# A change to a kernel

A Trainium2 kernel in raw Bass. Each change is traced through the code before it is run; then its result is given, and at the end why.

## The inputs

From the reference program:

~~~python
D_MODEL = 1024
BATCH = 1
SEQ = 256
DEPTH = 2
GRID_W = 64
CTX_LEN = 256
N_EVEN = (DEPTH + 1) // 2
N_ODD = DEPTH // 2
N_MOD = 6
A_HEAD_DIM = 64
A_WIDTH = D_MODEL // 2
A_HEADS = A_WIDTH // A_HEAD_DIM
DECAY_RANK = 64
ICLR_RANK = 64
GATE_RANK = 128
DECAY_SCALE = math.exp(-0.5)
GN_EPS = 64e-5
A_PROJ = 3 * A_WIDTH + 2 * DECAY_RANK + 2 * ICLR_RANK + GATE_RANK
A_SPLITS = (A_WIDTH, 2 * A_WIDTH, 3 * A_WIDTH,
            3 * A_WIDTH + DECAY_RANK, 3 * A_WIDTH + 2 * DECAY_RANK,
            3 * A_WIDTH + 2 * DECAY_RANK + ICLR_RANK, 3 * A_WIDTH + 2 * DECAY_RANK + 2 * ICLR_RANK)
B_WIDTH = D_MODEL // 2
B_BLOCK_DIM = 64
B_BLOCKS = B_WIDTH // B_BLOCK_DIM
CONV_W = 4
LRU_C = 8.0
EVEN_PROJ = A_PROJ + 2 * B_WIDTH
EVEN_MIX = A_WIDTH + B_WIDTH
C_QK_DIM = 64
C_V_DIM = 2 * C_QK_DIM
C_HEADS = D_MODEL // C_V_DIM
C_WIDTH = C_HEADS * C_V_DIM
Q_BLOCK = 128
ROPE_BASE = 10000.0
N_KEYS = 128
N_EXPERTS = N_KEYS * N_KEYS
PEER_HEADS = 8
PEER_QDIM = 256
~~~

The reference program's inputs, by name, type and shape:

~~~text
x: float32 [1, 256, 1024]
c: float32 [1, 1024]
ctx: float32 [1, 256, 1024]
c_ctx: float32 [1024]
w_mod: float32 [2, 1024, 6144]
b_mod: float32 [2, 6144]
even_w_in: float32 [1, 1024, 2944]
even_mu: float32 [1, 1920]
even_w_out: float32 [1, 1024, 1024]
rwkv_w0: float32 [1, 2, 512]
rwkv_w_up: float32 [1, 2, 64, 512]
rwkv_a0: float32 [1, 2, 512]
rwkv_a_up: float32 [1, 2, 64, 512]
rwkv_g_up: float32 [1, 128, 512]
rwkv_k_k: float32 [1, 512]
rwkv_k_a: float32 [1, 512]
rwkv_r_k: float32 [1, 8, 64]
rwkv_ln_w: float32 [1, 512]
rwkv_ln_b: float32 [1, 512]
lru_conv_w: float32 [1, 4, 512]
lru_conv_b: float32 [1, 512]
lru_wa: float32 [1, 2, 8, 64, 64]
lru_ba: float32 [1, 2, 512]
lru_wx: float32 [1, 2, 8, 64, 64]
lru_bx: float32 [1, 2, 512]
lru_lam: float32 [1, 2, 512]
attn_w_qkv: float32 [1, 1024, 3072]
attn_q_g: float32 [1, 64]
attn_k_g: float32 [1, 64]
attn_lam_q1: float32 [1, 64]
attn_lam_k1: float32 [1, 64]
attn_lam_q2: float32 [1, 64]
attn_lam_k2: float32 [1, 64]
attn_sub_g: float32 [1, 128]
attn_w_o: float32 [1, 1024, 1024]
peer_w_q: float32 [2, 1024, 2048]
peer_keys: float32 [2, 2, 128, 128]
peer_u: float32 [2, 16384, 1024]
peer_v: float32 [2, 16384, 1024]
~~~

## The kernel

This version passes the check below. Parts that the changes do not touch are left out, as marked.

~~~python
import math
from contextlib import ExitStack
import numpy as np
import concourse.bass as bass
from concourse import mybir
F32 = mybir.dt.float32
U32 = mybir.dt.uint32
ALU = mybir.AluOpType
ACT = mybir.ActivationFunctionType
AX = mybir.AxisListType.X
P = 128
D = 1024
KD = D // P
TILES = 4
TOK = TILES * P
SEG = TOK // 2
HEADS = 8
HD = 64
AW = HEADS * HD
PAIRS = AW // P
# ... lines 21 to 33 left out
LEVELS = 7
N_EXPERTS = 16384
TOPK = 16
# ... lines 37 to 40 left out
class Chain:
    def __init__(self, eng, sem):
        self.eng, self.sem, self.n = eng, sem, 0
    def __call__(self, ins):
        ins.then_inc(self.sem, 1)
        self.n = self.n + 1
        self.eng.wait_ge(self.sem, self.n)
class Phase:
    made = 0
    def __init__(self, nc, psum=True):
        self.nc, self.stack, self.handles = nc, ExitStack(), []
        Phase.made += 1
        if psum:
            self.ps = self.stack.enter_context(nc.psum_tensor(f"psum_{Phase.made}", [P, 8, 512], F32))
    def sb(self, name, shape, dt=F32):
        return self.stack.enter_context(self.nc.sbuf_tensor(f"{name}_{Phase.made}", shape, dt))
    def sems(self, *names):
        new = [self.nc.alloc_semaphore(f"{n}_{Phase.made}") for n in names]
        self.handles += new
        return new
    def __enter__(self):
        return self
    def __exit__(self, *why):
        if why[0] is None and self.handles:
            self.nc.clear_and_free_semaphores(self.handles)
            self.nc.all_engine_barrier()
        return self.stack.__exit__(*why)
def constants():
    i = np.arange(P)
# ... lines 70 to 78 stand in the diff
    for n in range(LEVELS):
        b = 1 << n
        low = ((t // (2 * b)) == (j // (2 * b))) & ((t // b) % 2 == 1) & ((j // b) % 2 == 0)
        lev[:, 0, n], lev[:, 1, n] = low, low.T
    inv = ROPE_BASE ** (-np.arange(16) / 16.0)
    n = np.arange(SEG)
    tab = np.zeros((SEG, 2, 2, 2, 16), np.float32)
    for axis, pos in enumerate((n // 64, n % 64)):
        ang = (pos[:, None].astype(np.float32) * inv[None].astype(np.float32)).astype(np.float64)
        tab[:, 0, axis] = np.cos(ang)[:, None]
        tab[:, 1, axis, 0], tab[:, 1, axis, 1] = -np.sin(ang), np.sin(ang)
    f = np.float32
    return {
        "c_ident": np.eye(P, dtype=f),
        "c_sel": (t % 32 == np.arange(2)[None]).astype(f),
        "c_tri": tri.astype(f),
        "c_ends": np.ascontiguousarray(ends.astype(f)),
        "c_seen": seen.astype(f),
        "c_level": lev,
        "c_blocks": ((t // HD) == (j // HD)).astype(f),
        "c_iota": np.tile(np.arange(TOPK, dtype=f), (P, 1)),
        "c_rope": np.ascontiguousarray(tab.reshape(2, P, 2, 64).transpose(1, 0, 2, 3)),
    }
def modulation(nc, a, ident, X, scol, sel, z, zT, wring, spare, modcol, load_next):
    HALVES, RING = 2 * FIRST_CHUNKS, MOD_RING
    TURN = 4
    with Phase(nc) as ph:
# ... lines 106 to 112 left out
        ps = ph.ps
        c_in, sel_in, b_in, scol_zero, scol_done, tanh_done, half_done, silu_done, part_mm, acc_done, sums_mm, row_done, col_mm, col_done = ph.sems(
            "c_in", "sel_in", "b_in", "scol_zero", "scol_done", "tanh_done", "half_done", "silu_done", "part_mm", "acc_done", "sums_mm", "row_done", "col_mm", "col_done")
        ss_done, mean_done, std_done, root_done, z_done, tr_mm, ev_done, zt_done = ph.sems(
            "ss_done", "mean_done", "std_done", "root_done", "z_done", "tr_mm", "ev_done", "zt_done")
        w_in = ph.sems(*[f"wmod0_in{i}" for i in range(RING)])
        with nc.Block() as block:
# ... lines 120 to 133 left out
            def _(act):
                act.wait_ge(c_in, 16)
                nc.scalar.activation(ctanh[:], cin[:], ACT.Tanh, scale=0.5).then_inc(tanh_done, 1)
                for t in range(TILES):
                    nc.scalar.activation(z[:, t], X[:, t], ACT.Square, accum_out=ss[:, t:t + 1]).then_inc(ss_done, 1)
                act.wait_ge(mean_done, 1)
                nc.scalar.activation(ss[:], ss[:], ACT.Sqrt).then_inc(std_done, 1)
                for g in range(2 * TILES):
                    act.wait_ge(tr_mm, g + 1)
                    t, half = g // 2, 4 * (g % 2)
                    nc.scalar.activation(zT[:, half:half + 4, t * P:(t + 1) * P],
                                         ps[:, TURN + g % 4].rearrange("p (c t) -> p c t", c=4), ACT.Copy).then_inc(ev_done, 1)
                for n in range(FIRST_CHUNKS):
                    act.wait_ge(part_mm, 2 * n + 2)
                    if n >= 2:
                        act.wait_ge(sums_mm, n - 1)
                    nc.scalar.activation(acc[:, n % 2], ps[:, n % 2], ACT.Copy).then_inc(acc_done, 1)
# ... lines 151 to 153 left out
            def _(dve):
# ... lines 155 to 167 left out
                for t in range(TILES):
                    nc.vector.tensor_scalar(z[:, t], X[:, t], ss[:, t:t + 1], None, ALU.mult).then_inc(z_done, 1)
                dve.wait_ge(b_in, 32)
                for n in range(FIRST_CHUNKS):
                    dve.wait_ge(sums_mm, n + 1)
# ... lines 173 to 181 left out
            def _(pe):
                for g in range(2 * TILES):
# ... lines 184 to 190 left out
                    m.then_inc(tr_mm, 1)
                def add_groups(n):
# ... lines 193 to 195 left out
                    nc.tensor.matmul(ps[0:2, 2 + n % 2], sel[:], acc[:, n % 2], start=True, stop=True).then_inc(sums_mm, 1)
# ... lines 197 to 236 left out
        nc.tensor.matmul(bank, ident, rhs, start=True, stop=True)
# ... lines 238 to 244 left out
def normalise(nc, ident, X, mod, modcol, zT, z, load_next):
    BANK = lambda k, seg: 4 * seg + k // 2
    with Phase(nc) as ph:
        ss = ph.sb("ss", [P, TILES])
        row = ph.sb("row", [2, 2 * D])
        ps = ph.ps
        row_in, ss_done, mean_done, std_done, root_done, z_done, tr_mm, col_mm, col_done = ph.sems(
            "row_in", "ss_done", "mean_done", "std_done", "root_done", "z_done", "tr_mm", "col_mm", "col_done")
        source = lambda k, seg: ps[:, BANK(k, seg), (k % 2) * SEG:(k % 2) * SEG + SEG]
        with nc.Block() as block:
# ... lines 255 to 259 left out
            def _(act):
                for t in range(2):
                    nc.scalar.activation(z[:, t], X[:, t], ACT.Square, accum_out=ss[:, t:t + 1]).then_inc(ss_done, 1)
# ... lines 263 to 265 left out
                for seg in range(2):
                    act.wait_ge(tr_mm, seg + 1)
                    shift_scale_act(nc, modcol, 1, zT, source, (0, 1, 4, 5), (seg,))
            @block.vector
            def _(dve):
                for t in range(2, TILES):
                    nc.vector.tensor_tensor_reduce(z[:, t], X[:, t], X[:, t], 1.0, 0.0, ALU.mult, ALU.add, ss[:, t:t + 1]).then_inc(ss_done, 1)
# ... lines 273 to 277 left out
                for t in range(TILES):
                    nc.vector.tensor_scalar(z[:, t], X[:, t], ss[:, t:t + 1], None, ALU.mult).then_inc(z_done, 1)
# ... lines 280 to 283 left out
                for seg in range(2):
                    dve.wait_ge(tr_mm, seg + 1)
                    shift_scale_dve(nc, modcol, 1, zT, source, (2, 3, 6, 7), (seg,))
            @block.tensor
            def _(pe):
# ... lines 289 to 291 left out
                for t in range(TILES):
# ... lines 293 to 298 left out
                    if t % 2:
                        m.then_inc(tr_mm, 1)
def project_even(nc, a, ident, zT, paR, rkv, kk, low, xb, gateF, wmod, wmod_in, wring, w_in, gw, gcol, gate_in):
# ... lines 302 to 306 left out
    with Phase(nc) as ph:
# ... lines 308 to 314 left out
        ps = ph.ps
        turn_mm, turned, ss_done, std_done = ph.sems("turn_mm", "turned", "ss_done", "std_done")
        c_in, mm_done, evac_done, pad_used, own, zero_done = ph.sems(
            "c_in", "mm_done", "evac_done", "pad_used", "prj_dve", "zero_done")
        with nc.Block() as block:
# ... lines 320 to 351 left out
            def _(act):
                act.wait_ge(zero_done, 1)
                for c in range(IN_CHUNKS):
                    act.wait_ge(mm_done, c + 1)
                    if c < PADDED:
# ... lines 357 to 359 left out
                        nc.scalar.activation(pads[:, c % PADS, :, 2:2 + SEG], bank, ACT.Copy).then_inc(evac_done, 1)
# ... lines 361 to 363 left out
                    for g in TURNED.get(c, ()):
                        act.wait_ge(turn_mm, g + 1)
                        nc.scalar.activation(rkv[:, g % 3, g // 3], ps[:, 6 + g % 2], ACT.Copy).then_inc(turned, 1)
# ... lines 367 to 413 left out
def rglru(nc, a, xb, gateF, yT, mod, scol, sel, wmod, wmod_in, rows, row_out, gw, gcol, gate_in):
    with Phase(nc) as ph:
# ... lines 416 to 428 left out
        ps = ph.ps
        scol_zero, scol_ready, part_mm, acc_done, sums_mm, row_done = ph.sems(
            "scol_zero", "scol_ready", "part_mm", "acc_done", "sums_mm", "row_done")
        b_in = ph.sems(*[f"brow_in{i}" for i in range(SLOTS)])
# ... lines 433 to 435 left out
        spx, spe, spl, gate_mm, th_done, la_done, a_done, v_done, m_done, ix_done, own = ph.sems(
            "sp_abs", "sp_exp", "sp_ln", "gate_mm", "th_done", "la_done", "a_done", "v_done",
            "m_done", "ix_done", "lru_dve")
        with nc.Block() as block:
# ... lines 440 to 459 left out
            def _(pe):
                def add_groups(n):
# ... lines 462 to 464 left out
                    nc.tensor.matmul(ps[0:2, 6 + n % 2], sel[:], acc[:, n % 2], start=True, stop=True).then_inc(sums_mm, 1)
# ... lines 466 to 489 left out
            def _(act):
                act.wait_ge(spx, 1)
                nc.scalar.activation(sp_a[:], sp_a[:], ACT.Exp, scale=-1.0).then_inc(spe, 1)
# ... lines 493 to 501 left out
                def copy_part(n):
                    act.wait_ge(part_mm, 2 * n + 2)
                    if n >= 2:
                        act.wait_ge(sums_mm, n - 1)
                    nc.scalar.activation(acc[:, n % 2], ps[:, 4 + n % 2], ACT.Copy).then_inc(acc_done, 1)
                gates(0)
                for u in range(8):
# ... lines 509 to 513 left out
                    nc.scalar.activation(aa[:, u], la[:, u % 2], ACT.Exp).then_inc(a_done, 1)
                    nc.scalar.activation(tn[:, u % 2, 0], la[:, u % 2], ACT.Tanh, scale=-1.0).then_inc(a_done, 1)
                    nc.scalar.activation(tn[:, u % 2, 1], la[:, u % 2], ACT.Exp, scale=2.0).then_inc(a_done, 1)
# ... lines 517 to 525 left out
            def _(dve):
# ... lines 527 to 561 left out
                def mod_row(n):
                    dve.wait_ge(sums_mm, n + 1)
# ... lines 564 to 581 left out
                    scan(u)
def rwkv_scan(nc, a, ident, low, rkv, kk, O, KT, rows_out):
    UNITS = [(0, 0), (1, 1), (0, 1), (1, 0), (0, 2), (1, 3), (0, 3), (1, 2)]
    NU = len(UNITS)
    seen_tile = {}
# ... lines 587 to 593 stand in the diff
        blocks = ph.sb("blocks", [P, P])
        k_a = ph.sb("k_a", [P, AW])
        up = ph.sb("up", [P, 2, 2, AW])
        lr = ph.sb("lr", [P, 2, 2, TOK])
        lw = ph.sb("lw", [P, AW])
        na = ph.sb("na", [P, AW])
        t1 = ph.sb("t1", [P, AW])
        ex = ph.sb("ex", [P, 3, AW])
        qt = ph.sb("qt", [P, AW])
        rb = ph.sb("rb", [P, AW])
        qb = ph.sb("qb", [P, 2, HEADS, 2, HD])
# ... lines 605 to 610 left out
        NE2 = ph.sb("NE", [P, 2, HEADS, 2, P])
        BF = ph.sb("BF", [P, HEADS, 2, P])
        T = ph.sb("T", [P, HEADS, P])
        TT = ph.sb("TT", [P, HEADS, P])
        X = ph.sb("X", [P, HEADS, P])
        WU = ph.sb("WU", [P, 2, AW])
        W, U = WU[:, 0], WU[:, 1]
        RpF = X
        GT = low[:, WD].rearrange("p (a t) -> p a t", a=PAIRS)
        H = low[:, AD, 0:PAIRS * HD].rearrange("p (a v) -> p a v", a=PAIRS)
# ... lines 621 to 632 stand in the diff
        pair_at = lambda h: slice(P * (h // 2), P * (h // 2) + P)
        heads_of = lambda i: (4 * (i // 2) + i % 2, 4 * (i // 2) + i % 2 + 2)
# ... lines 635 to 640 stand in the diff
        with nc.Block() as block:
            @block.sync
            def _(sp):
                sp.dma_start(up[:], a["up"]).then_inc(up_in, 16)
                for dst, src in ((tri[:], a["c_tri"]), (k_a[:], a["rows"][:, 1]), (ends_w[:], a["c_ends"]), (seen[:], a["c_seen"]),
                                 (level[:], a["c_level"]), (blocks[:], a["c_blocks"])):
# ... lines 647 to 650 left out
            def _(pe):
                def lora(n):
                    d, t = UNITS[n]
                    if n >= 1:
                        pe.wait_ge(bv_done, n)
                        pe.wait_ge(seen_done, 8 * n - 6)
                    for g in range(2):
                        nc.tensor.matmul(ps[:, 6 + g], lr[:, g, d, t * P:(t + 1) * P], up[:, g, d],
                                         start=True, stop=True).then_inc(lora_mm, 1)
                def sums(n):
# ... lines 661 to 668 stand in the diff
                        pe.wait_ge(exp_done, 3 * n + 3)
                        for p in range(PAIRS):
                            m = nc.tensor.matmul(ps[:, 7, 2 * p:2 * p + 2], lw[:, p * P:(p + 1) * P], ends_w[:, d], start=True, stop=True)
                        m.then_inc(ends_mm, 1)
                    operands = ((qt, q_done), (rb, rb_done), (bn[:, n % 2], bn_done), (kb[:, n % 2], kb_done))
                    for i in part:
# ... lines 675 to 677 left out
                        if i >= 2:
                            pe.wait_ge(tr_done, 4 * n + i - 1)
# ... lines 680 to 682 left out
                        m.then_inc(tr_mm, 1)
# ... lines 684 to 690 left out
                def scores_ae(n, pair):
                    if pair < 2:
                        pe.wait_ge(tr_done, 4 * n + 4)
                    scores(n, bF, AE_BANKS, ae_mm, pair)
# ... lines 695 to 702 left out
                for n, (d, t) in enumerate(UNITS):
                    b = n % 2
                    NE = NE2[:, b]
                    if n == 0:
                        scores_ae(n, 0)
                        scores_ae(n, 1)
                    if n >= 1:
# ... lines 710 to 728 stand in the diff
                        for g in range(2):
                            if g == 1 and n + 1 < NU:
                                if lv == SUMS_AT:
                                    sums(n + 1)
                                if lv in TURN_AT:
# ... lines 734 to 751 stand in the diff
                                m = nc.tensor.matmul(ps[:, 6, cols(h)], BF[:, h, 0], rkv[:, 2, t, cols(h)], start=True, stop=True)
                            m.then_inc(bv_mm, 1)
                        for g in range(2):
                            if lv == LORA_AT and g == 1 and n + 1 < NU:
                                lora(n + 1)
                            pe.wait_ge(x_done, 2 * ((LEVELS - 1) * n + lv - 1) + g + 1)
                            if lv < LEVELS - 1:
                                pe.wait_ge(tv_done, 2 * ((LEVELS - 2) * n + lv - 1) + g + 1)
                            else:
                                pe.wait_ge(tt_done, 2 * n + g + 1)
                            for h in range(4 * g, 4 * g + 4):
                                if lv < LEVELS - 1:
                                    m = nc.tensor.matmul(ps[:, 2 + g, (h % 4) * P:(h % 4) * P + P], TT[:, h], X[:, h], start=True, stop=True)
                                else:
                                    m = nc.tensor.matmul(ps[from_[d], 2 + g, cols(h)], X[into[d], h, 0:HD], TT[into[d], h, into[d]],
                                                         start=True, stop=True)
                            m.then_inc(y_mm, 1)
                    pe.wait_ge(y_done, 2 * LEVELS * (n + 1))
                    pe.wait_ge(qb_done, n + 1)
                    for h in range(HEADS):
                        m = nc.tensor.matmul(ps[:, h // 4, (h % 4) * P:(h % 4) * P + P], TT[:, h],
                                             qb[:, b, h].rearrange("p x d -> p (x d)"), start=True, stop=True)
                    m.then_inc(wu_mm, 1)
# ... lines 775 to 777 left out
                    pe.wait_ge(wu_low, n + 1)
                    pe.wait_ge(wu_high, n + 1)
                    for h in range(HEADS):
                        m = nc.tensor.matmul(ps[half(h), 2, pair_at(h)], W[:, cols(h)], NE[:, h, 1], start=True, stop=True)
                    m.then_inc(r_mm, 1)
                    for p in range(PAIRS):
                        pc = slice(p * P, p * P + P)
# ... lines 785 to 787 left out
                    m.then_inc(g_mm, 1)
                    pe.wait_ge(s0_done, n + 1)
                    pe.wait_ge(r_done, n + 1)
                    for p in range(PAIRS):
                        if p == PAIRS // 2:
                            pe.wait_ge(g_done, 2 * n + 1)
                            for q in range(PAIRS):
                                m = nc.tensor.matmul(ps[:, 0, q * HD:q * HD + HD], GT[:, q], S0[:, q], start=True, stop=True)
# ... lines 796 to 799 left out
                        for h in two:
                            nc.tensor.matmul(ps[half(h), 1, pair_at(h)], U[:, cols(h)], NE[:, h, 1], start=False, stop=False)
                        for h in two:
                            m = nc.tensor.matmul(ps[half(h), 1, pair_at(h)], S0[half(h), p], RpF[half(h), p], start=False, stop=True)
                    m.then_inc(o_mm, 1)
            @block.scalar
            def _(act):
# ... lines 807 to 813 stand in the diff
                    nc.scalar.activation(lw[:], ps[:, 6], ACT.Tanh, scale=0.5).then_inc(lora_th, 1)
                    act.wait_ge(lora_mm, 2 * n + 2)
                    nc.scalar.activation(na[:], ps[:, 7], ACT.Tanh, scale=0.5).then_inc(lora_th, 1)
# ... lines 817 to 827 stand in the diff
                        act.wait_ge(ends_mm, n + 1)
                        nc.scalar.activation(ends[:, b], ps[:, 7, 0:2 * PAIRS].rearrange("p (a b) -> p a b", b=2), ACT.Exp).then_inc(ends_done, 1)
                    for i in part:
                        act.wait_ge(tr_mm, 4 * n + i + 1)
                        if i < 2:
                            nc.scalar.activation(qrF[:, b, :, i], ps[:, 6 + i].rearrange("p (a t) -> p a t", a=PAIRS), ACT.Copy).then_inc(tr_done, 1)
                            continue
                        nc.scalar.activation((bF, kF)[i - 2][:, b], ps[:, 4 + i].rearrange("p (a t) -> p a t", a=PAIRS),
                                             ACT.Copy).then_inc(tr_done, 1)
                act.wait_ge(lr0_zero, 1)
                act.wait_ge(lr1_zero, 1)
                for d in range(2):
                    rows = slice(HD * d, HD * d + HD)
                    nc.scalar.activation(lr[rows, 0, d], low[rows, WD], ACT.Tanh).then_inc(pre_done, 1)
                    nc.scalar.activation(lr[rows, 1, d], low[rows, AD], ACT.Copy).then_inc(pre_done, 1)
# ... lines 843 to 845 left out
                for n, (d, t) in enumerate(UNITS):
                    for lv in range(1, LEVELS):
                        for g in range(2):
                            if g == 1 and n + 1 < NU:
                                if lv == SUMS_AT:
# ... lines 851 to 868 stand in the diff
                        if lv == LORA_AT and n + 1 < NU:
                            lora(n + 1)
                    act.wait_ge(wu_mm, n + 1)
                    nc.scalar.activation(wu_heads(0), wu_bank(0), ACT.Copy).then_inc(wu_low, 1)
            @block.gpsimd
            def _(pool):
                step = Chain(pool, pool_own)
                tt = nc.gpsimd.tensor_tensor
                split = lambda x: x.rearrange("p (h d) -> p h d", h=HEADS)
                def prepare(n):
# ... lines 879 to 882 left out
                    nc.gpsimd.tensor_scalar(lw[:], lw[:], -0.5 * DECAY_SCALE, -0.5 * DECAY_SCALE, ALU.mult, ALU.add).then_inc(lw_done, 1)
                    nc.gpsimd.tensor_scalar(na[:], na[:], -0.5, -0.5, ALU.mult, ALU.add).then_inc(na_done, 1)
                    pool.wait_ge(na_done, n + 1)
                    if n == 0:
                        step(tt(bn[:, b], na[:], kk[:, t], ALU.mult))
                        pool.wait_ge(exp_done, 3)
                        tt(bn[:, b], bn[:, b], ex[:, 1], ALU.mult).then_inc(bn_done, 1)
                        tt(qb[:, b, :, 0], split(kk[:, t]), split(ex[:, 2]), ALU.mult).then_inc(qb_done, 1)
# ... lines 891 to 895 left out
                    step(tt(t1[:], k, t1[:], ALU.subtract))
# ... lines 897 to 901 left out
                    pool.wait_ge(exp_done, 3 * n + 3)
                    if n >= 2:
                        pool.wait_ge(o_mm, n - 1)
                    if n >= 1:
                        pool.wait_ge(tr_mm, 4 * n)
                    tt(qt[:], kk[:, t], ex[:, 2], ALU.mult).then_inc(q_done, 1)
                    tt(rb[:], r, ex[:, 0], ALU.mult).then_inc(rb_done, 1)
                    tt(bn[:, b], na[:], ex[:, 1], ALU.mult).then_inc(bn_done, 1)
                    tt(kb[:, b], t1[:], ex[:, 1], ALU.mult).then_inc(kb_done, 1)
                    tt(qb[:, b, :, 0], split(kk[:, t]), split(ex[:, 2]), ALU.mult).then_inc(qb_done, 1)
                    pool.wait_ge(kb_done, n + 1)
                step(nc.gpsimd.memset(lr[:, :, 0], 0.0))
                nc.gpsimd.memset(lr[HD:HD + 1, :, 0], 1.0).then_inc(lr0_zero, 1)
                pool.wait_ge(lr0_zero, 1)
                nc.gpsimd.memset(S[:], 0.0).then_inc(state_zero, 1)
                pool.wait_ge(state_zero, 1)
                pool.wait_ge(c_in, 16 * 6)
# ... lines 919 to 925 stand in the diff
                        prepare(n + 1)
            @block.vector
            def _(dve):
                step = Chain(dve, dve_own)
# ... lines 930 to 933 left out
                dve.wait_ge(state_zero, 1)
                d, t = UNITS[0]
                dve.wait_ge(na_done, 1)
                step(nc.vector.tensor_scalar(t1[:], na[:], 1.0, None, ALU.add))
# ... lines 938 to 943 stand in the diff
                tt(kb[:, 0], t1[:], ex[:, 1], ALU.mult).then_inc(kb_done, 1)
                step(nc.vector.tensor_copy(KT[:, t], t1[:]))
                def masked(dst, bank, n, i):
                    h = heads_of(i)[0]
                    nc.vector.tensor_tensor(dst[:, h:h + 3:2].rearrange("p h a t -> p h (a t)"),
                                            ps[:, bank].rearrange("p (h t) -> p h t", h=2),
                                            seen[:, UNITS[n][0]].unsqueeze(1).broadcast_to([P, 2, 2 * P]), ALU.mult).then_inc(seen_done, 1)
                def masked_ne(n, i):
                    dve.wait_ge(ae_mm, 4 * n + i + 1)
                    masked(NE2[:, n % 2], AE_BANKS[i], n, i)
                def masked_bf(n, i):
                    dve.wait_ge(bf_mm, 4 * n + i + 1)
                    masked(BF, BF_BANKS[i], n, i)
# ... lines 957 to 986 stand in the diff
                            if lv < LEVELS - 1:
# ... lines 988 to 993 stand in the diff
                                                      ).then_inc(y_done, 1)
                    mid = ends[:, b, :, 0:1].broadcast_to([P, PAIRS, HD])
                    tail = ends[:, b, :, 1:2].broadcast_to([P, PAIRS, HD])
                    dve.wait_ge(ends_done, n + 1)
                    nc.vector.tensor_tensor(S0[:], S[:, d], mid, ALU.mult).then_inc(s0_done, 1)
                    dve.wait_ge(wu_mm, n + 1)
                    nc.vector.tensor_copy(wu_heads(1), wu_bank(1)).then_inc(wu_high, 1)
                    dve.wait_ge(r_mm, n + 1)
                    dve.wait_ge(x_done, 2 * (LEVELS - 1) * (n + 1))
                    nc.vector.tensor_tensor(RpF[:, 0:PAIRS], ps[:, 2].rearrange("p (a t) -> p a t", a=PAIRS),
                                            qrF[:, b, :, 1], ALU.add).then_inc(r_done, 1)
                    dve.wait_ge(g_mm, n + 1)
                    step(nc.vector.tensor_tensor(GT, ps[:, 4].rearrange("p (a t) -> p a t", a=PAIRS),
                                                 blocks[:].unsqueeze(1).broadcast_to([P, PAIRS, P]), ALU.mult))
                    nc.vector.tensor_tensor(GT, GT, ident[:].unsqueeze(1).broadcast_to([P, PAIRS, P]), ALU.add).then_inc(g_done, 1)
                    for e in range(2):
                        rows = slice(HD * e, HD * e + HD)
                        ins = nc.vector.tensor_copy(H[rows], ps[rows, 5].rearrange("p (a e v) -> p a e v", a=PAIRS, e=2)[:, :, e])
                        if e == 0:
                            step(ins)
                    ins.then_inc(g_done, 1)
                    if n + 1 < NU:
# ... lines 1016 to 1027 left out
def rwkv_finish(nc, a, ident, low, rkv, O, KT, yT, mod, scol, sel):
    with Phase(nc) as ph:
# ... lines 1030 to 1043 left out
        wmod_in = ph.sems(*[f"wnext_in{i}" for i in range(HALVES)])
        scol_zero, scol_ready, o_read, part_mm, acc_done, rsum_mm, rsum_done, row_done, b_in, rows_out, row_own = ph.sems(
            "scol_zero", "scol_ready", "o_read", "part_mm", "acc_done", "rsum_mm", "rsum_done", "row_done", "b_in", "rows_out", "row_own")
        ps = ph.ps
        shift_in, sq_done, sum_done, gt_done = ph.sems("shift_in", "sq_done", "sum_done", "gt_done")
        c_in, th_done, sg_done, o_mm, g_mm, var_done, std_done, rk_done, bonus_done, tr_mm, ev_done, own, pool_own = ph.sems(
# ... lines 1050 to 1055 left out
        with nc.Block() as block:
# ... lines 1057 to 1070 left out
            def _(act):
# ... lines 1072 to 1074 left out
                for c in range(4):
                    act.wait_ge(g_mm, c + 1)
                    nc.scalar.activation(gT[:, c], ps[:, c], ACT.Copy).then_inc(gt_done, 1)
                act.wait_ge(var_done, 1)
                nc.scalar.activation(st[:], st[:], ACT.Sqrt).then_inc(std_done, 1)
                for n in range(FIRST_CHUNKS):
# ... lines 1081 to 1083 left out
                    nc.scalar.activation(acc[:, n % 2], ps[:, 4 + n % 2], ACT.Copy).then_inc(acc_done, 1)
                    act.wait_ge(rsum_mm, n + 1)
                    nc.scalar.activation(row_[:, n], ps[0:2, 6 + n % 2], ACT.Copy).then_inc(rsum_done, 1)
# ... lines 1087 to 1101 left out
            def _(dve):
# ... lines 1103 to 1112 left out
                tt(heads(O[:]), heads(ps[:, 4:8]), wide(st), ALU.subtract).then_inc(o_read, 1)
                dve.wait_ge(sq_done, 1)
                step(nc.vector.tensor_reduce(stat(st), heads(sq[:]), AX, ALU.add))
                nc.vector.tensor_scalar(st[:], st[:], 1.0 / HD, GN_EPS, ALU.mult, ALU.add).then_inc(var_done, 1)
# ... lines 1117 to 1130 left out
                for c in range(4):
                    dve.wait_ge(tr_mm, c + 1)
# ... lines 1133 to 1135 left out
            def _(pe):
# ... lines 1137 to 1142 left out
                for c in range(4):
                    nc.tensor.matmul(ps[:, c], g_up[:, c * P:(c + 1) * P], sg[:], start=True, stop=True).then_inc(g_mm, 1)
# ... lines 1145 to 1158 left out
                for c in range(4):
# ... lines 1160 to 1162 left out
                    m.then_inc(tr_mm, 1)
def out_and_experts(nc, a, layer, ident, tiles, weight, yT, X, mod):
# ... lines 1165 to 1173 left out
    NU = len(tiles) * HEADS
# ... lines 1175 to 1179 left out
    with Phase(nc) as ph:
# ... lines 1181 to 1209 left out
        ex = ph.sb("ex", [P, TOPK])
# ... lines 1211 to 1218 left out
        ps = ph.ps
        q_mm, q_done, s_mm, s_done = ph.sems("q_mm", "q_done", "s_mm", "s_done")
        k_in, wf_in, wq0_in, wq1_in, g2_in = ph.sems("k_in", "wf_in", "wq0_in", "wq1_in", "g2_in")
        g1_in, bc_in = ph.sems("g1_first", "g1_second"), ph.sems("bc_first", "bc_second")
        wq_in = (wq0_in, wq1_in)
        w_in = ph.sems(*[f"wout_in{k}" for k in range(KD)])
        proj_mm, ps_read, x_done, ss_done, mean_done, std_done, h_done, tr_mm, ev_done, table_done, out_own = ph.sems(
            "proj_mm", "ps_read", "x_done", "ss_done", "mean_done", "std_done", "h_done", "tr_mm", "ev_done", "table_done", "out_own")
        (c_in, routed, max_done, exp_done, dot_done, gelu_done, diag_done, mm_done, out_done, h_ready, added, route_own, unit_own,
         tile_own, pad_done) = ph.sems(
            "c_in", "routed", "max_done", "exp_done", "dot_done", "gelu_done", "diag_done", "mm_done", "out_done", "h_ready", "added",
            "route_own", "unit_own", "tile_own", "pad_done")
        row_in = ph.sems(*[f"row_in{i}" for i in range(RING)])
        pooled_done, = ph.sems("pooled_done")
# ... lines 1233 to 1243 left out
        with nc.Block() as block:
            @block.sync
            def _(sp):
# ... lines 1247 to 1259 left out
                sp.wait_ge(x_done, NT)
# ... lines 1261 to 1281 left out
            def _(act):
                by_head = scores[:, 0:HEADS * NT].rearrange("p (t h) s n -> p t h s n", h=HEADS)
                def copy_query(slot, m, t0):
# ... lines 1285 to 1287 left out
                    nc.scalar.activation(qT[:, m, t0 * P:N], q_bank(m)[:, t0 * P:N], ACT.Copy).then_inc(q_done, 1)
                def copy_scores(slot, m, t0):
                    act.wait_ge(s_mm, slot * 2 + m + 1)
                    head = slot - HEADS if t0 else slot
                    nc.scalar.activation(by_head[:, t0:NT, bass.ds(head, 1), m],
                                         s_bank(m)[:, t0 * P:N].rearrange("p (t h n) -> p t h n", t=NT - t0, h=1),
                                         ACT.Copy).then_inc(s_done, 1)
                def unit(n, slot, t0=0):
                    for j in range(TOPK):
                        if j == EXP_AT:
                            act.wait_ge(max_done, n + 2)
                            nc.scalar.activation(ex[:], best[:], ACT.Exp, bias=nmax[:], accum_out=total[:]).then_inc(exp_done, 1)
# ... lines 1300 to 1305 left out
                def next_h(i):
                    nc.scalar.activation(hcur[:].unsqueeze(1), h[:, bass.ds(i, 1)], ACT.Copy).then_inc(h_ready, 1)
# ... lines 1308 to 1483 left out
            def _(dve):
# ... lines 1485 to 1488 left out
                def route_part(step, n, part, scored=None):
                    flat = cand[:].rearrange("p i j -> p (i j)")
# ... lines 1491 to 1629 left out
        ps = ph.ps
# ... lines 1631 to 1714 left out
def attention(nc, a, ident, qk, v, oT, mod, mod_acc):
    NU = 2 * HEADS
    SCALE = HD ** -0.5
    DEEP, TURN, OUT = 3, 6, 7
    with Phase(nc) as ph:
# ... lines 1720 to 1740 left out
        ps = ph.ps
        ones_done, late_mm, late_done, lb_in, late_out = ph.sems("ones_done", "late_mm", "late_done", "lb_in", "late_out")
        c_in, ls_done, lam_exp, tr_mm, tr_done, s_mm, max_done, exp_done, a_done, at_mm, at_done, pv_mm, sq_done, o_done, var_done, std_done, on_done, ot_mm, ot_done, own = ph.sems(
# ... lines 1744 to 1901 left out
def build(nc, a, out):
    mod = nc.dram_tensor("modulation_rows", [2, 2, 6 * D], F32, kind="Internal").ap()
    with ExitStack() as ctx:
        def sb(stack, name, shape):
            return stack.enter_context(nc.sbuf_tensor(name, shape, F32))
        ident = sb(ctx, "ident", [P, P])
        X = sb(ctx, "X", [P, TILES, D])
# ... lines 1909 to 2027 left out
def kernel(**inputs):
# ... lines 2029 to 2031 left out
    ins = arrays({k: np.asarray(x) for k, x in inputs.items()})
# ... lines 2033 to 2037 left out
~~~

## The check

Each version is built for the chip and then run in the instruction-level simulator with its race detector on. The run must end, and the outputs must be finite and agree with the reference within bounds. A version can fail by a data race, a semaphore race, a deadlock, NaN or inf, wrong values, a read of memory that it has not written, or a refusal by the build. The simulator fills memory that was never written with NaN and refuses most reads of bytes that still belong to an earlier tile.

## Change 1, to the kernel above

~~~diff
--- before.py
+++ after.py
@@ -70,9 +70,7 @@
     t, j = i[:, None], i[None, :]
     half = P // 2
     centre = [(t < half) * 1.0, (t >= half) * 1.0]
-    incl = [(t <= j) * 1.0 - centre[0], (t >= j) * 1.0 - centre[1]]
-    excl = [(t < j) * 1.0 - centre[0], (t > j) * 1.0 - centre[1]]
-    tri = np.stack([np.stack([a, b], 1) for a, b in zip(incl, excl)], 1)
+    tri = np.stack([(t <= j) * 1.0 - centre[0], (t >= j) * 1.0 - centre[1]], 1)
     ends = np.stack([np.stack([centre[0], centre[1]], 1)[:, :, 0], np.stack([centre[1], centre[0]], 1)[:, :, 0]], 1)
     seen = np.stack([np.concatenate([t < j, t <= j], 1), np.concatenate([t > j, t >= j], 1)], 1)
     lev = np.zeros((P, 2, LEVELS, P), np.uint32)
@@ -587,7 +585,7 @@
     for n, (_, t) in enumerate(UNITS):
         seen_tile.setdefault(t, n)
     with Phase(nc) as ph:
-        tri = ph.sb("tri", [P, 2, 2, P])
+        tri = ph.sb("tri", [P, 2, P])
         ends_w = ph.sb("ends_w", [P, 2, 2])
         seen = ph.sb("seen", [P, 2, 2 * P])
         level = ph.sb("level", [P, 2, LEVELS, P], U32)
@@ -621,12 +619,13 @@
         S = ph.sb("S", [P, 2, PAIRS, HD])
         S0 = ph.sb("S0", [P, PAIRS, HD])
         ps = ph.ps
+        sub_done, = ph.sems("sub_done")
         (up_in, c_in, lr0_zero, lr1_zero, state_zero, pre_done, lora_mm, lora_th, lw_done, na_done, sums_mm, exp_done, ends_mm, ends_done, q_done, rb_done, bn_done, kb_done, qb_done,
-         tr_mm, tr_done, pool_own, dve_own, ae_mm, bf_mm, seen_done, bv_mm, bv_done, init_done, x_mm, x_done, tt_mm, tt_done, tv_done, y_mm, y_done,
+         tr_mm, tr_done, pool_own, dve_own, ae_mm, bf_mm, seen_done, bv_mm, bv_done, init_done, x_mm, x_done, tt_done, tv_done, y_mm, y_done,
          wu_mm, wu_low, wu_high, r_mm, r_done, g_mm, g_done, s0_done, s_mm, s_done, o_mm, o_done) = ph.sems(
             "up_in", "c_in", "lr0_zero", "lr1_zero", "state_zero", "pre_done", "lora_mm", "lora_th", "lw_done", "na_done", "sums_mm", "exp_done", "ends_mm", "ends_done", "q_done", "rb_done",
             "bn_done", "kb_done", "qb_done", "tr_mm", "tr_done", "rwkv_pool", "rwkv_dve", "ae_mm", "bf_mm", "seen_done", "bv_mm", "bv_done",
-            "init_done", "x_mm", "x_done", "tt_mm", "tt_done", "tv_done", "y_mm", "y_done", "wu_mm", "wu_low", "wu_high", "r_mm", "r_done", "g_mm",
+            "init_done", "x_mm", "x_done", "tt_done", "tv_done", "y_mm", "y_done", "wu_mm", "wu_low", "wu_high", "r_mm", "r_done", "g_mm",
             "g_done", "s0_done", "s_mm", "s_done", "o_mm", "o_done")
         half = lambda h: slice(HD * (h % 2), HD * (h % 2) + HD)
         cols = lambda h: slice(HD * h, HD * h + HD)
@@ -635,6 +634,7 @@
         from_, into = (slice(0, HD), slice(HD, P)), (slice(HD, P), slice(0, HD))
         place = lambda h: (h % 4) // 2 * 256
         AE_BANKS, BF_BANKS = (6, 7, 4, 5), (0, 1, 2, 3)
+        x_bank = lambda lv, g: (4 if lv == 1 else 0) + g
         wu_heads = lambda g: WU[:, :, g * AW // 2:(g + 1) * AW // 2].rearrange("p x (h d) -> p h x d", h=4)
         wu_bank = lambda g: ps[:, g].rearrange("p (h x d) -> p h x d", h=4, x=2)
         LORA_AT, SUMS_AT, TURN_AT = 1, 3, {4: (0, 1), 5: (2,), 6: (3,)}
@@ -661,8 +661,7 @@
                     d, t = UNITS[n]
                     pe.wait_ge(lora_th, 2 * n + 2)
                     pe.wait_ge(lw_done, n + 1)
-                    for g in range(2):
-                        nc.tensor.matmul(ps[:, 6 + g], tri[:, d, g], lw[:], start=True, stop=True).then_inc(sums_mm, 1)
+                    nc.tensor.matmul(ps[:, 6], tri[:, d], lw[:], start=True, stop=True).then_inc(sums_mm, 1)
                 def turn(n, part):
                     d, t = UNITS[n]
                     if 0 in part:
@@ -710,19 +709,12 @@
                         pe.wait_ge(g_done, 2 * n)
                     scores_ae(n, 2)
                     scores_ae(n, 3)
-                    def first_turn(g):
-                        pe.wait_ge(seen_done, 8 * n + 2 * g + 2)
-                        for h in range(4 * g, 4 * g + 4):
-                            m = nc.tensor.transpose(ps[:, 6 + g, (h % 4) * P:(h % 4) * P + P], NE[:, h, 0], ident[:])
-                        m.then_inc(x_mm, 1)
-                    first_turn(0)
                     if n >= 1:
                         pe.wait_ge(s_done, n)
                         pe.wait_ge(r_done, n)
                         pe.wait_ge(o_done, n)
                     scores(n, kF, BF_BANKS, bf_mm, 0)
                     scores(n, kF, BF_BANKS, bf_mm, 1)
-                    first_turn(1)
                     scores(n, kF, BF_BANKS, bf_mm, 2)
                     scores(n, kF, BF_BANKS, bf_mm, 3)
                     for lv in range(1, LEVELS):
@@ -734,18 +726,14 @@
                                     turn(n + 1, TURN_AT[lv])
                             pe.wait_ge(y_done, 2 * (LEVELS * n + lv - 1) + g + 1)
                             if lv == 1:
-                                pe.wait_ge(seen_done, 8 * n + 5 + g)
+                                pe.wait_ge(seen_done, 8 * n + 4)
                             for h in range(4 * g, 4 * g + 4):
                                 if lv == LEVELS - 1:
                                     m = nc.tensor.matmul(ps[into[d], g, cols(h)], NE[from_[d], h, 0, into[d]], T[from_[d], h, from_[d]],
                                                          start=True, stop=True)
                                 else:
-                                    m = nc.tensor.matmul(ps[:, g, (h % 4) * P:(h % 4) * P + P], NE[:, h, 0], T[:, h], start=True, stop=True)
+                                    m = nc.tensor.matmul(ps[:, x_bank(lv, g), (h % 4) * P:(h % 4) * P + P], NE[:, h, 0], T[:, h], start=True, stop=True)
                             m.then_inc(x_mm, 1)
-                            if lv == LEVELS - 1:
-                                for h in range(4 * g, 4 * g + 4):
-                                    m = nc.tensor.transpose(ps[:, 4 + g, (h % 4) * P:(h % 4) * P + P], T[:, h], ident[:])
-                                m.then_inc(tt_mm, 1)
                         if lv == 1:
                             pe.wait_ge(seen_done, 8 * n + 8)
                             for h in range(HEADS):
@@ -807,7 +795,7 @@
                 def lora(n):
                     act.wait_ge(lora_mm, 2 * n + 1)
                     if n >= 1:
-                        act.wait_ge(sums_mm, 2 * n)
+                        act.wait_ge(sums_mm, n)
                         act.wait_ge(ends_mm, n)
                         act.wait_ge(kb_done, n)
                         act.wait_ge(bn_done, n)
@@ -817,11 +805,11 @@
                 def sums(n):
                     if n >= 1:
                         act.wait_ge(qb_done, n)
-                    act.wait_ge(sums_mm, 2 * n + 1)
+                    act.wait_ge(sums_mm, n + 1)
                     nc.scalar.activation(ex[:, 0], ps[:, 6], ACT.Exp).then_inc(exp_done, 1)
                     nc.scalar.activation(ex[:, 1], ps[:, 6], ACT.Exp, scale=-1.0).then_inc(exp_done, 1)
-                    act.wait_ge(sums_mm, 2 * n + 2)
-                    nc.scalar.activation(ex[:, 2], ps[:, 7], ACT.Exp).then_inc(exp_done, 1)
+                    act.wait_ge(sub_done, n + 1)
+                    nc.scalar.activation(ex[:, 2], ex[:, 2], ACT.Exp).then_inc(exp_done, 1)
                 def turn(n, part):
                     b = n % 2
                     if 0 in part:
@@ -851,18 +839,14 @@
                                     sums(n + 1)
                                 if lv in TURN_AT:
                                     turn(n + 1, TURN_AT[lv])
-                            act.wait_ge(x_mm, 2 * (LEVELS * n + lv) + g + 1)
+                            act.wait_ge(x_mm, 2 * ((LEVELS - 1) * n + lv - 1) + g + 1)
                             if lv < LEVELS - 1:
-                                nc.scalar.activation(X[:, 4 * g:4 * g + 4], ps[:, g].rearrange("p (h t) -> p h t", h=4),
+                                nc.scalar.activation(X[:, 4 * g:4 * g + 4], ps[:, x_bank(lv, g)].rearrange("p (h t) -> p h t", h=4),
                                                      ACT.Copy).then_inc(x_done, 1)
                             else:
                                 nc.scalar.activation(X[into[d], 4 * g:4 * g + 4, 0:HD],
                                                      ps[into[d], g, 4 * HD * g:4 * HD * g + 4 * HD].rearrange("p (h t) -> p h t", h=4),
                                                      ACT.Copy).then_inc(x_done, 1)
-                            if lv == LEVELS - 1:
-                                act.wait_ge(tt_mm, 2 * n + g + 1)
-                                nc.scalar.activation(TT[:, 4 * g:4 * g + 4], ps[:, 4 + g].rearrange("p (h t) -> p h t", h=4),
-                                                     ACT.Copy).then_inc(tt_done, 1)
                         if lv == 1:
                             act.wait_ge(bv_mm, n + 1)
                             nc.scalar.activation(qb[:, n % 2, :, 1], ps[:, 6].rearrange("p (h d) -> p h d", h=HEADS), ACT.Copy).then_inc(bv_done, 1)
@@ -919,7 +903,7 @@
                 for n in range(NU):
                     if n >= 1:
                         pool.wait_ge(wu_mm, n)
-                    nc.gpsimd.tensor_copy(T[:], ident[:].unsqueeze(1).broadcast_to([P, HEADS, P])).then_inc(init_done, 1)
+                    nc.gpsimd.tensor_copy(TT[:], ident[:].unsqueeze(1).broadcast_to([P, HEADS, P])).then_inc(init_done, 1)
                     if n == 0:
                         prepare(0)
                     if n + 1 < NU:
@@ -938,6 +922,12 @@
                 step(tt(t1[:], t1[:], k_a[:], ALU.mult))
                 step(tt(t1[:], t1[:], rkv[:, 1, t], ALU.mult))
                 step(tt(t1[:], rkv[:, 1, t], t1[:], ALU.subtract))
+                def exclusive(n):
+                    dve.wait_ge(sums_mm, n + 1)
+                    if n >= 1:
+                        dve.wait_ge(qb_done, n)
+                    tt(ex[:, 2], ps[:, 6], lw[:], ALU.subtract).then_inc(sub_done, 1)
+                exclusive(0)
                 dve.wait_ge(exp_done, 3)
                 tt(qt[:], kk[:, t], ex[:, 2], ALU.mult).then_inc(q_done, 1)
                 tt(rb[:], rkv[:, 0, t], ex[:, 0], ALU.mult).then_inc(rb_done, 1)
@@ -957,30 +947,38 @@
                 for n, (d, t) in enumerate(UNITS):
                     b = n % 2
                     NE = NE2[:, b]
+                    flat = lambda x, g: x[:, 4 * g:4 * g + 4].rearrange("p h t -> p (h t)")
                     def first_level(g):
-                        dve.wait_ge(x_mm, 2 * LEVELS * n + g + 1)
-                        nc.vector.copy_predicated(T[:, 4 * g:4 * g + 4], level[:, d, 0].unsqueeze(1).broadcast_to([P, 4, P]),
-                                                  ps[:, 6 + g].rearrange("p (h t) -> p h t", h=4)).then_inc(y_done, 1)
+                        dve.wait_ge(seen_done, 8 * n + 2 * g + 2)
+                        nc.vector.copy_predicated(TT[:, 4 * g:4 * g + 4], level[:, 1 - d, 0].unsqueeze(1).broadcast_to([P, 4, P]),
+                                                  NE[:, 4 * g:4 * g + 4, 0]).then_inc(tv_done, 1)
+                        dve.wait_ge(tv_done, 2 * (LEVELS - 2) * n + g + 1)
+                        nc.vector.transpose(flat(T, g), flat(TT, g)).then_inc(y_done, 1)
                     def turn_blocks(lv, g):
                         dve.wait_ge(y_done, 2 * (LEVELS * n + lv - 1) + g + 1)
-                        hs = slice(4 * g, 4 * g + 4)
-                        nc.vector.transpose(TT[:, hs].rearrange("p h t -> p (h t)"),
-                                            T[:, hs].rearrange("p h t -> p (h t)")).then_inc(tv_done, 1)
+                        nc.vector.transpose(flat(TT, g), flat(T, g)).then_inc(tv_done, 1)
+                    def turn_off_blocks(g):
+                        dve.wait_ge(y_done, 2 * (LEVELS * n + LEVELS - 2) + g + 1)
+                        for lo in (0, HD):
+                            r, c = (slice(lo + HD // 2, lo + HD), slice(lo, lo + HD // 2))[::1 - 2 * d]
+                            ins = nc.vector.transpose(TT[c, 4 * g:4 * g + 4, r], T[r, 4 * g:4 * g + 4, c])
+                            if lo == 0:
+                                step(ins)
+                        ins.then_inc(tt_done, 1)
                     if n == 0:
                         masked_ne(0, 0)
                         masked_ne(0, 1)
+                    dve.wait_ge(init_done, n + 1)
+                    first_level(0)
                     masked_ne(n, 2)
                     masked_ne(n, 3)
-                    dve.wait_ge(init_done, n + 1)
-                    first_level(0)
-                    turn_blocks(1, 0)
-                    masked_bf(n, 0)
                     first_level(1)
-                    turn_blocks(1, 1)
-                    for i in range(1, 4):
+                    for i in range(4):
                         masked_bf(n, i)
                     for lv in range(1, LEVELS):
                         mask = level[:, d, lv].unsqueeze(1).broadcast_to([P, 4, P])
+                        if lv == SUMS_AT and n + 1 < NU:
+                            exclusive(n + 1)
                         for g in range(2):
                             hs = slice(4 * g, 4 * g + 4)
                             dve.wait_ge(y_mm, 2 * ((LEVELS - 1) * n + lv - 1) + g + 1)
@@ -988,6 +986,8 @@
                                 nc.vector.copy_predicated(T[:, hs], mask, ps[:, 2 + g].rearrange("p (h t) -> p h t", h=4)).then_inc(y_done, 1)
                                 if lv + 1 < LEVELS - 1:
                                     turn_blocks(lv + 1, g)
+                                else:
+                                    turn_off_blocks(g)
                             else:
                                 nc.vector.tensor_copy(TT[from_[d], hs, into[d]],
                                                       ps[from_[d], 2 + g, 4 * HD * g:4 * HD * g + 4 * HD].rearrange("p (h t) -> p h t", h=4)
~~~

### Trace

1. Hunks in order.
- `constants`: `tri` becomes [P, 2, P], inclusive only.
- SBUF `tri` becomes [P, 2, P].
- `sub_done` is added; `tt_mm` is dropped.
- `x_bank` is 4+g at level 1, else g.
- PE `sums`: one matmul into bank 6.
- PE: `first_turn` removed, the level-1 wait becomes 8n+4, the `tt_mm` transposes go.
- ACT: `sums_mm` counts halve, `ex[:, 2]` is exponentiated in place, `x_mm` is recounted, the TT copy goes.
- Pool initialises `TT` instead of `T`.
- DVE: `exclusive`, new `first_level`, `turn_off_blocks`, reordered masks.

2. Is the subtraction the same sum? The old exclusive matrix differed from the inclusive one only at t == j, so row j of its product is the inclusive row minus `lw[j]`. `tt(ex[:, 2], ps[:, 6], lw[:], ALU.subtract)` gives that for both directions. It has one PSUM input and one SBUF input, which VectorE may take. The stacked constant is [128, 2, 128] and fits the tile.

3. Counts of `sums_mm`: one per unit. Unit 0 waits for 1, unit 4 for 5, unit 7 for 8. `lora(n)` waits for n before it rewrites `lw`. The DVE read of `lw` is also over by then, since ACT's own `sums` waited for `sub_done`. The write of `ex[:, 2]` waits for `qb_done` n, Pool's last reader of the previous unit. PE's later use of bank 6 in `turn` follows `pe.wait_ge(exp_done, 3 * n + 3)`, and the third Exp follows `sub_done`. Those hazards are closed.

4. Who reads bank 6 after the matmul? ACT: `act.wait_ge(sums_mm, n + 1)`, then two activations from `ps[:, 6]`. DVE: `dve.wait_ge(sums_mm, n + 1)`, then a tensor_tensor from `ps[:, 6]`. The same increment releases both. `sub_done` orders only ACT's third activation, which reads `ex[:, 2]`, not PSUM. For n = 0, DVE reaches `exclusive(0)` after its `t1` chain, while ACT may be inside either Exp. For n+1 at level 3, DVE waits before its g = 0 work and ACT arrives at g == 1; both can be parked when the matmul completes. No line makes one reader wait for the other.

5. Are two reads harmless? The Trainium skill's PSUM page says ScalarE and VectorE touching the same bank and quadrant at once raises a collision, reads against reads included, with wrong data for the readers. Both reads here span all 128 partitions and all 512 columns. Elsewhere the printed code splits banks between these engines: `normalise` gives ACT k = 0, 1, 4, 5 and DVE k = 2, 3, 6, 7, so banks 0, 2 against 1, 3; `wu_bank(0)` goes to ACT and `wu_bank(1)` to DVE. The old `sums` left both banks to ACT alone. This is an unordered bank conflict.

6. Does `exclusive(n + 1)` before level 3 deadlock? PE at level 3 issues x for g = 0, then `sums(n + 1)`, then x for g = 1, then y. `sums` needs `lora_th` and `lw_done` of the next unit, begun at level 1 without DVE's level 3. The y work DVE delays for comes after `sums` in PE order anyway. The lines of `prepare` at 879 to 882 are left out. On printed lines there is no cycle.

7. First level. Pool writes identity into `TT` after `wu_mm` n, and PE's earlier readers of T and TT have finished by then, since matmuls complete in order. `seen_done` 8n+2 covers NE heads 0 to 3, 8n+4 heads 4 to 7. Mask `1 - d` is the transposed mask, so TT is right. Then `dve.wait_ge(tv_done, 10n + g + 1)` precedes the 32×32 block transpose into T. At this level blocks are 2×2, inside 32, so T is complete and fully written.

8. `tv_done`: two from `first_level`, eight from `turn_blocks` 2 to 5, ten per unit. PE's waits at level 1 (10n+g+1), level 2 (10n+3+g) and level 5 (10n+9+g) match. `y_done` stays at 14 per unit. `x_mm` is now 12 per unit: ACT at unit 0 level 1 waits for 1 and 2, unit 3 level 4 for 43 and 44, unit 7 level 6 for 95 and 96, the total.

9. Banks at level 1. PE writes 4 and 5 after `seen_done` 8n+4, when the NE masks have finished reading them. The y matmuls into 2 and 3 follow the printed 8n+8 wait before `bv_mm`, which also protects banks 0 and 1 for level 2. `g_mm` rewrites 4 and 5 long after ACT's level-1 copies, which `x_done` gates. `lora` into bank 7 is covered by `seen_done`, now that no turn uses it.

10. `turn_off_blocks`. After level 5, T has one new 32×32 block per 64. For d = 0 it is rows lo+32.., columns lo..; the slice pair gives that, and `[::-1]` swaps it for d = 1. Its wait is 14n+10+g+1, level 5's own increment. `y_mm` was waited before T was copied, so PE has finished with TT for those heads. `step` orders the lo = 0 half and `tt_done` counts 2n+g+1 for PE. The instruction has one SBUF input, with input and output in different quadrants; the skill's two-input hang needs two tensor inputs. How the builder takes a three-dimensional transpose operand is not shown.

11. Weighing. Levels, masks, counts and rewritten buffers hold. What remains is step 4: ACT and DVE read bank 6 at once, released by one count and ordered by nothing. The doubt is whether the simulator's detector counts two reads as a bank conflict, as the chip does; the operand form in step 10 is a lesser doubt. The forecast is a PSUM bank conflict, met first in unit 0 at `exclusive(0)` against the first two Exps.

Verdict before the run: it fails with a data race (chance of passing: 44 in 100).

### Result

The version failed with a data race.

~~~text
PsumBankConflict: PSUM bank conflict (core 0): DVE READ(psum_5) and the earlier Activation READ(psum_5) both use PSUM bank 6, partitions 0-31, and nothing orders them: the earlier instruction is Activation instruction #128 and engine DVE is only synchronized with Activation instructions through #126.
Prior Instruction I-3618 : ACT Activation out=[dt.float32@ex_5_set+512:[[1536, 128], [1, 512]]] in=[dt.float32@psum_5_set+3072:[[4096, 128], [1, 512]], 0, -1, 0] func=ActivationFunctionType.Exp  update:S[exp_done_5]++1
Current Instruction I-4248 : DVE TensorTensor wait:S[sums_mm_5]>=1 out=[dt.float32@ex_5_set+1024:[[1536, 128], [1, 512]]] in=[dt.float32@psum_5_set+3072:[[4096, 128], [1, 512]], dt.float32@lw_5_set:[[512, 128], [1, 512]]] op=AluOpType.subtract  update:S[sub_done_5]++1
~~~

## Trying a fix

Steps 4 and 5 found this fault. The prior instruction is ACT's Exp on bank 6, without the scale of the second. The current one is DVE's subtract, released by `sums_mm_5` at 1. A repair must order DVE's read after both Exps: `exp_done` 3n+2, since the third Exp waits for `sub_done`.

~~~diff
--- before.py
+++ after.py
@@ -925,4 +925,5 @@
                 def exclusive(n):
                     dve.wait_ge(sums_mm, n + 1)
+                    dve.wait_ge(exp_done, 3 * n + 2)
                     if n >= 1:
                         dve.wait_ge(qb_done, n)
~~~

Each unit gives three `exp_done` increments, and the third needs `sub_done`, so 3n+2 means both PSUM reads are over. At level 3 the new wait rests on ACT's g = 0 copy and on PE's `sums`, which need only level-2 `y_done` from DVE, so no printed line closes a cycle. PE rewrites bank 6 only after `exp_done` 3n+3. What remains is a hidden fault, most likely in the three-dimensional transposes of `turn_off_blocks`. A pass is the likelier outcome. Chance of passing: 79 in 100.

The patched version passed the check.

The run shows that a wait for both Exps is enough and that the new wait closes no cycle in the check; the patched version was not run on a chip. It cures the fault. DVE's subtraction, and its level-3 work behind it, can no longer start before ACT's two Exps end. The try's "must" is too strong: the rule asks only that the reads be ordered, and holding both Exps until `sub_done` would order them too. One reading is false: "without the scale of the second". `ex_5_set+512` is `ex[:, 1]`, written by the `scale=-1.0` Exp.

## Why change 1 failed

The deciding rule comes from the Trainium skill's PSUM page: two different engines on one bank and quadrant at once collide, read against read included. The check enforces it. Before the change ACT alone read banks 6 and 7 in `sums`, so there were no reads by two different engines there to collide. A chip would be harmed whenever the reads overlap: error 1004 and mostly wrong data for the readers. The failing version on a chip: not run.

The trace in hindsight. The forecast was right, and steps 4 and 5 decided it. One claim is false as written: step 9's "now that no turn uses it". Of the two turns only `first_turn` left bank 7; `turn` still uses it, since ACT copies `ps[:, 6 + i]` for i = 1. The conclusion there survives through the `tr_done` wait in `scores_ae`. The result settles step 11's doubt: the checker does report two reads. The patched version's pass settles that the build takes step 10's transpose operand, and that the check meets no deadlock over step 6's left-out `prepare` lines.

To carry over. When a change gives a second engine a read of a PSUM bank in a quadrant that another engine reads, check that the two reads are ordered: a shared wait on the producing matmul does not order them against each other, and reads against reads collide when they overlap in time.
